# A change to a kernel

A Trainium2 kernel in raw Bass. Each change is traced through the code before it is run; then its result is given, and at the end why.

## The inputs

From the reference program:

~~~python
D_MODEL = 1024
BATCH = 1
SEQ = 512
DEPTH = 1
HEAD_DIM = 64
DSA_HEADS = 8
DIFF_HEADS = 4
DIFF_DIM = 64
IDX_HEADS = 8
IDX_DIM = 64
TOPK_MAX = 256
D_FF = 4 * D_MODEL
ROPE_THETA = 10000.0
EPS = 1e-6
Q_BLOCK = 128
NEG = -1e30
DSA_W = DSA_HEADS * HEAD_DIM
DIFF_W = DIFF_HEADS * 2 * DIFF_DIM
MIX_W = DSA_W + DIFF_W
IN_SIZES = (DSA_W, DSA_W, DSA_W,
            IDX_HEADS * IDX_DIM, IDX_DIM, IDX_HEADS,
            DIFF_W, DIFF_W, DIFF_W)
IN_COLS = int(sum(IN_SIZES))
SPLIT_POINTS = tuple(int(v) for v in np.cumsum(IN_SIZES)[:-1])
f32 = jnp.float32
N_HEADS_ATTN = 8
N_KV_HEADS = 2
HEAD_DIM_ATTN = 64
ATTN_GROUP = N_HEADS_ATTN // N_KV_HEADS
WINDOW = 128
ATTN_BLOCK = WINDOW
N_REL_BUCKETS = 32
REL_MAX_DISTANCE = 128
N_HEADS_MLSTM = 4
HEAD_DIM_MLSTM = 128
MLSTM_CHUNK = 64
CONV_WIDTH = 5
ATTN_Q_W = N_HEADS_ATTN * HEAD_DIM_ATTN
ATTN_KV_W = N_KV_HEADS * HEAD_DIM_ATTN
MLSTM_W = N_HEADS_MLSTM * HEAD_DIM_MLSTM
MLSTM_GATE_W = 2 * 2 * N_HEADS_MLSTM
def setup_inputs(seed=0):
    out = dict(first_inputs(seed))
    for name, value in second_inputs(seed + 1).items():
        if name != "x":
            out[name + "_2"] = value
    return out
def setup_inputs(seed=0):
    import zlib
    import numpy as np
    out = dict(_drawn_inputs(seed))
    spreads = {}
    factors = {'g_post_mix': 2.721,
     'g_pre_mlp': 2.857,
     'g_post_mlp': 2.903,
     'lambda_q1': 8.0,
     'norm1_g_2': 8.0,
     'attn_q_gain_2': 8.0,
     'attn_k_gain_2': 8.0,
     'attn_sink_2': 8.0,
     'rel_bias_table_2': 2.926,
     'mlstm_conv_b_2': 64.0,
     'mlstm_out_gain_2': 8.0,
     'merge_b_2': 8.0,
     'norm2_g_2': 4.714,
     'b_router_group_2': 5.27,
     'b_router_expert_2': 7.163}
    for name, (base, spread) in spreads.items():
        noise = np.random.default_rng([zlib.crc32(name.encode()), seed]).standard_normal(out[name].shape)
        drawn = base * np.exp(spread * noise) if base else spread * noise
        out[name] = __import__('jax').numpy.asarray(drawn.astype(out[name].dtype))
    for name, factor in factors.items():
        out[name] = (out[name] * factor).astype(out[name].dtype)
    return out
~~~

## The kernel

This version passes the check below. Parts that the changes do not touch are left out, as marked.

~~~python
import math
from contextlib import ExitStack
import numpy as np
import concourse.bass as bass
from concourse import mybir
F32 = mybir.dt.float32
I32 = mybir.dt.int32
ALU = mybir.AluOpType
ACT = mybir.ActivationFunctionType
AX = mybir.AxisListType
P = 128
D = 1024
SEQ = 512
NT = SEQ // P
KT = D // P
HD = 64
# ... lines 17 to 26 left out
DM = 128
MROWS = 36
# ... lines 29 to 74 left out
for at, m in enumerate(LOADS[N_PLACES:]):
# ... lines 76 to 79 left out
QA2, KVA2, QM, KM, VM, OM, GM, MG = 0, 512, 768, 1280, 1792, 2304, 2816, 2832
def build(nc, io, out):
    ctx = ExitStack()
    with ctx:
# ... lines 84 to 87 left out
        ps = ctx.enter_context(nc.psum_tensor("ps", [P, 8, 512], F32))
        W = sb("W", [P, 8 * 4096 + 8 * 516])
        ring = [W[:, s * 4096:(s + 1) * 4096] for s in range(2)]
        R = W[:, 2 * 4096:6 * 4096]
        x = W[:, 6 * 4096:7 * 4096].rearrange("p (i d) -> p i d", i=NT)
        hT = W[:, 7 * 4096:8 * 4096].rearrange("p (k t) -> p k t", k=KT)
        mix = sb("mix", [P, NT, D])
# ... lines 95 to 104 left out
        stage = sb("stage", [P, 2, D])
# ... lines 106 to 160 left out
        vext = R[:, 4096:6160].rearrange("p (i h e) -> p i h e", i=NT, h=4)
        sigT = R[:, 6160:8208].rearrange("p (c t) -> p c t", c=4)
        bias = R[:, 8208:11280].rearrange("p (h t) -> p h t", h=8)
        qT = R[:, 11280:13328].rearrange("p (c t) -> p c t", c=4)
        kdup = R[:, 13328:14352].rearrange("p (g t) -> p g t", g=2)
        va2 = mix[:, 3, 512:1024].rearrange("p (i c) -> p i c", i=NT)
# ... lines 167 to 170 left out
        convin = cbuf[:, :].rearrange("p (c t) -> p c t", c=8)
        merged = cbuf[:, 0:4096].rearrange("p (c t) -> p c t", c=8)
        def gate_view(c):
            base = cbuf if c < 2 else R
            return base[:, 2048 * (c % 2):2048 * (c % 2 + 1)].rearrange("p (j t) -> p j t", j=4)
# ... lines 176 to 187 left out
        WO_BSUM = ("M4", "M3", "M7", "M1", "M6")
        WO_FINAL = (19, 20, 21, 22)
        def wo_b(k, c):
            return ring_view(C_WO2 + c, KT, 512)[:, 4 * k:4 * k + 4, :]
        side_h = [parts(x[:, n, :]) for n in range(4)]
# ... lines 193 to 203 stand in the diff
        lfw = gw[2].rearrange("p (q i c) -> p q i c", q=3, i=NT)
        rows = yT[0:MROWS, 0:4, :]
        one_row = yT[0:MROWS, 4, :]
# ... lines 207 to 210 left out
        colsb = gw[3].rearrange("p (q i r) -> p q i r", q=3, i=NT)
# ... lines 212 to 295 left out
        C_UP = len(chunks)
# ... lines 297 to 304 stand in the diff
            return ring[c % 2][:, 0:k * n].rearrange("p (k n) -> p k n", k=k)
        def gates_view(c):
            return ring_view(c, KT, 272)[:, :, 256:272]
# ... lines 308 to 315 left out
        ring_load = [sem(f"ring_load{s}") for s in range(2)]
        branch_load, aside_load = sem("branch_load"), sem("aside_load")
        up_prod, up_kept, up_read, u_out = sem("up_prod"), sem("up_kept"), sem("up_read"), sem("u_out")
        w_sums, t_sums = sem("w_sums"), sem("t_sums")
        down_prod, down_kept, down_read = sem("down_prod"), sem("down_kept"), sem("down_read")
# ... lines 321 to 323 left out
        turn_src, turn_done, turn_evac = sem("turn_src"), sem("turn_done"), sem("turn_evac")
# ... lines 325 to 338 left out
        vext_done, va2_done, sig_done = sem("vext_done"), sem("va2_done"), sem("sig_done")
        sq_done, ssb_done, hstd_done, qkn_done, kdup_done = (
            sem("sq_done"), sem("ssb_done"), sem("hstd_done"), sem("qkn_done"), sem("kdup_done"))
# ... lines 342 to 344 left out
        grow_done, grow_evac, scan_done, gcol_done, acol_ready, em_ready = (
            sem("grow_done"), sem("grow_evac"), sem("scan_done"), sem("gcol_done"), sem("acol_ready"),
            sem("em_ready"))
# ... lines 348 to 352 left out
        side_prod, side_kept, side_read = sem("side_prod"), sem("side_kept"), sem("side_read")
# ... lines 354 to 374 left out
        G1 = [("rope", 0, c, qiT[:, c, :]) for c in range(4)]
# ... lines 376 to 390 left out
            return (BESIDE1 + a // 2, a % 2) if a < 24 else None
# ... lines 392 to 402 stand in the diff
            return list(enumerate(IDX))[n:n + 4] if n >= 0 else []
        diffs, topks = [], []
        for i in range(NT):
            w = (i + 1) * P
            cm = cmask[:, 512 - w:512]
            for h in range(4):
                maps = [(qdT[64 * c:64 * c + 64, h, i * P:(i + 1) * P], kdT[64 * c:64 * c + 64, h, 0:w], cm)
                        for c in range(2)]
                diffs.append(dict(maps=maps, w=w, k0=0, v=vd, vc=(h * P, (h + 1) * P), oc=(h * P, (h + 1) * P),
                                  kind="diff", tile=i, h=h, g=i, dc=16 * i + 2 * h, last=h == 3, scale=HD ** -0.5))
# ... lines 413 to 438 left out
# ... lines 439 to 445 stand in the diff
            if it_[1] != ASIDE:
                chunk_done[it_[1]] = (proj_done, g + 1)
# ... lines 448 to 454 stand in the diff
# ... lines 455 to 461 left out
        def down_count(n, name):
            return DOWN_ORDER.index((n, name)) + 1
        def up_view(c):
            if c < 2:
                return R[:, 4096 * (3 - c):4096 * (4 - c)].rearrange("p (k n) -> p k n", k=KT)
# ... lines 467 to 473 stand in the diff
        def up_bank_free(c, name):
            p = PRODUCTS.index(name)
# ... lines 476 to 479 left out
# ... lines 480 to 490 stand in the diff
# ... lines 491 to 499 left out
        def turned_by(n, i):
            if n in (T_MIX, T_MLP):
                return 8 + sum(len(turned_halves(a)) for a, _ in TURNS1[:TURNS1.index((n, i)) + 1])
            return {T_PRE: 0, T_N1: 20, T_BR: 28, T_N2: 32}[n] + len(turned_halves(n)) * (i + 1)
# ... lines 504 to 518 left out
        def _(sp):
# ... lines 520 to 559 left out
            for n in range(2, 8):
# ... lines 561 to 563 left out
                sp.dma_start(up_view(n), up_cols(slice(n * 512, (n + 1) * 512))).then_inc(ring_load[(C_UP + n) % 2], 16)
            for n in range(8):
                half, q = n // 4, n % 4
                load(C_DOWN + n, io["w_down"][0][q * 1024:(q + 1) * 1024, half * 512:(half + 1) * 512]
# ... lines 568 to 576 stand in the diff
# ... lines 577 to 582 left out
            def fixed(m):
                src = by_place if m // 3 < 2 and m % 3 < 2 else source
                sp.dma_start(weights(m), src[m % 3][m // 3]).then_inc(piece_load[m], 16)
            for half in range(2):
# ... lines 587 to 598 left out
# ... lines 599 to 605 stand in the diff
                    fixed(1)
                    fixed(2)
            for half in range(2):
# ... lines 609 to 615 stand in the diff
            sp.wait_ge(t_sums, 45)
            sp.wait_ge(y_done, 18 + 2 * WO.index("M3"))
# ... lines 618 to 679 left out
        def _(pool):
# ... lines 681 to 716 left out
            def side_h_sum(n, a, b):
# ... lines 718 to 757 stand in the diff
                               ).then_inc(gb_load, 16)
            def out_sum(name, a, b, op):
                pool.tensor_tensor(wo_bsum[name], a, b, op).then_inc(w_sums, 1)
# ... lines 761 to 846 left out
        def _(pe):
# ... lines 848 to 854 left out
            def turn(n, tiles=range(NT)):
                for i in tiles:
                    src = mix if n in (T_MIX, T_BR) else x if n == T_N2 else None
                    if n == T_N2:
                        pe.wait_ge(x_ready, WO_FINAL[i])
                    elif n in NORM:
                        pe.wait_ge(turn_src, 4 * NORM[n] + i + 1)
                    elif n == T_MIX:
                        pe.wait_ge(o_evac, i + 1)
                    else:
                        pe.wait_ge(mnorm_done, i + 1)
                    for half in turned_halves(n):
                        b = turn_bank(n, i, half)
                        take(b)
                        for k in range(4):
                            f = (4 * half + k) * P
                            t = src[:, i, f:f + P] if src is not None else stage[:, i % 2, f:f + P]
                            ins = pe.transpose(ps[:, b, k * P:(k + 1) * P], t, ident[:, :])
                        ins.then_inc(turn_done, 1)
                        turns[0] += 1
                        free_when[b] = (last_taken, half + 1) if (n, i) == (T_N2, NT - 1) else (turn_evac, turns[0])
# ... lines 876 to 880 left out
            def group(bank, wait, value):
                take(bank)
                free_when[bank] = (wait, value)
# ... lines 884 to 1108 left out
            for part in (down_lower, down_p7, down_p4):
                for n in (6, 7):
                    part(n)
            for name in PRODUCTS:
# ... lines 1113 to 1119 stand in the diff
                group(b, hstd_done, q)
                pe.matmul(ps[:, b, :], ones[:, :], stage[:, 0, (q % 2) * 512:(q % 2) * 512 + 512],
                          start=True, stop=True).then_inc(ssb_done, 1)
# ... lines 1123 to 1130 left out
            def gate_columns():
                pe.wait_ge(scan_done, 1)
                take(3)
                for q, row in enumerate(COL_ROWS):
                    for i in range(NT):
                        n = q * NT + i
                        ins = pe.transpose(ps[:, 3, n * MROWS:(n + 1) * MROWS], rows[0:MROWS, row, i * P:(i + 1) * P],
                                           ident[0:MROWS, 0:MROWS])
                ins.then_inc(gcol_done, 1)
                free_when[3] = (em_ready, 1)
            def dense(n):
                kind, c, j = G2[n]
# ... lines 1143 to 1145 left out
                if kind == "knorm":
                    group(bank, qkn_done, 1)
# ... lines 1148 to 1164 stand in the diff
                    for t in range(2):
# ... lines 1166 to 1170 left out
            def side_product(n):
                c, name = n // 7, PRODUCTS[n % 7]
# ... lines 1173 to 1179 stand in the diff
                elif name == "P5":
                    lhs, rhs = w_s[0], side_h[0]
                    pe.wait_ge(w_sums, 64 + 4 * c + 1)
                    pe.wait_ge(t_sums, 37)
                    group(bank, side_kept, 2 * c + 2)
                else:
                    if name == "P2":
                        lhs, rhs = wv[:, 4:8, 0:256], hT[:, 4:8, 0:256]
# ... lines 1188 to 1191 left out
                    elif name == "P3":
                        lhs, rhs = w_s[2], hT[:, 4:8, 256:512]
                        pe.wait_ge(w_sums, 64 + 4 * c + 3)
                    elif name == "P7":
                        lhs, rhs = w_s[0], side_h[2]
                        pe.wait_ge(w_sums, 64 + 4 * c + 4)
                        pe.wait_ge(t_sums, 39)
                    else:
# ... lines 1200 to 1214 stand in the diff
                for q in range(2):
# ... lines 1216 to 1220 left out
            def spread_roots(pair, banks):
                pe.wait_ge(pair_roots, pair + 1)
                for q, bank in enumerate(banks):
                    group(bank, qkn_done, 2 * pair + q + 2)
                    for i in range(NT):
                        for h in range(2):
                            at = 16 * pair + 8 * q + 2 * i + h
# ... lines 1228 to 1241 stand in the diff
                h, dr = r // 2, r % 2
                group(4, wexp_done, 7 * (r + 1))
# ... lines 1244 to 1264 left out
            def window_pairs():
# ... lines 1266 to 1292 left out
                for a in range(len(PAIRS) + 3):
# ... lines 1294 to 1303 left out
                    if a == 1:
                        spread_roots(1, (6, 7))
            window_pairs()
# ... lines 1307 to 1319 stand in the diff
                side_product(next(following))
                num(r)
                if r % 2:
# ... lines 1323 to 1335 stand in the diff
                c = C_MERGE + 4 + half
                pe.wait_ge(turn_evac, turned_by(T_BR, NT - 1))
# ... lines 1338 to 1351 left out
            def wo_product(name, halves=range(2), chain=None):
                n = WO.index(name)
                lhs = wo_asum[name] if name in wo_asum else wo_a[0][0] if name == "M3" else wo_a[1][1]
                if name in wo_bsum:
                    rhs = wo_bsum[name]
                    pe.wait_ge(w_sums, 97 + WO_BSUM.index(name))
                else:
                    c = 1 if name == "M5" else 0
                    rhs = wo_b(c, c)
                    pe.wait_ge(ring_load[(C_WO2 + c) % 2], 16 * ((C_WO2 + c) // 2 + 1))
                if name in wo_asum:
                    pe.wait_ge(t_sums, 41 + WO_ASUM.index(name))
# ... lines 1364 to 1533 left out
        def _(act):
# ... lines 1535 to 1679 left out
            def silu(c):
                act.wait_ge(conv_done, c + 1)
                act.activation(qkT[:, c, :], qkT[:, c, :], ACT.Silu, bias=convb[:, c:c + 1]).then_inc(qk_ready, 1)
            def head_std():
                act.wait_ge(ssb_done, 1)
                act.activation(stage[:, 1, 512:1024], ps[:, 1, :], ACT.Sqrt,
                               bias=epsc[:, 0:1], scale=1.0 / HD).then_inc(hstd_done, 1)
# ... lines 1687 to 1694 left out
            def side_keep(n):
                c, name = n // 7, PRODUCTS[n % 7]
                if name not in ("P1", "P5"):
                    return
                first = name == "P1"
# ... lines 1700 to 1707 stand in the diff
                g = n + len(G1)
# ... lines 1709 to 1718 stand in the diff
                    act.activation(va2[:, 2 * c:2 * c + 2, :], src[:, 0:288].rearrange("p (t n) -> p t n", t=2)[:, :, 0:P],
                                   ACT.Copy).then_inc(va2_done, 1)
                    if c == 1:
                        fv = G[:, :, :].rearrange("p i (d k h) -> p k i d h", d=2, k=2)[:, 1]
                        lv = [lfw[:, q, :, :].rearrange("p i (d h) -> p i d h", d=2) for q in range(3)]
# ... lines 1724 to 1743 stand in the diff
# ... lines 1744 to 1752 left out
                def take_turned(p):
                    for un in PAIRS[p]:
# ... lines 1755 to 1759 left out
                        act.activation(pT[un["h"] // 4][:, 0:w // P, hh],
                                       ps[:, 2 + u % 2, 0:w].rearrange("p (k t) -> p k t", t=P), ACT.Copy).then_inc(pt_ready, 1)
                for a in range(len(PAIRS) + 3):
                    if 0 <= a - 2 < len(PAIRS):
# ... lines 1764 to 1778 stand in the diff
            act.wait_ge(pv_done, N_UNITS1 + NT)
            act.wait_ge(acol_ready, 1)
            def weights_out(r):
# ... lines 1782 to 1785 left out
                for j in range(NT):
# ... lines 1787 to 1790 left out
                    if lo < hi:
                        act.activation(E[:, r % 2, j, lo:hi], ps[:, 4, lo:hi], ACT.Exp, bias=a_col
# ... lines 1793 to 1817 stand in the diff
                    act.activation(stage[:, 0, (a % 2) * 512:(a % 2) * 512 + 512], mix[:, a, 512:1024], ACT.Square
                                   ).then_inc(o_sq, 1)
                if a >= 1:
                    act.wait_ge(o_ss, NT + a)
# ... lines 1822 to 1835 stand in the diff
                act.wait_ge(logits_done, t + 1)
                act.activation(lgT[:, t * P:(t + 1) * P], ps[0:64 + NG + NE, 5 + 2 * (t % 2), 0:P], ACT.Copy).then_inc(route_act, 1)
# ... lines 1838 to 1920 left out
        def _(dve):
# ... lines 1922 to 2081 left out
                        dve.tensor_scalar(nm[:, m:m + 1], mx[:, m:m + 1], -un["scale"], None, ALU.mult
                                          ).then_inc(negmax, 1)
# ... lines 2084 to 2134 left out
            def wide(v):
                return v.rearrange("p (a b) -> p a b", a=2)
# ... lines 2137 to 2240 left out
                dve.tensor_tensor(ptb[:, 1, :], both, bank["P3"], ALU.add).then_inc(up_read, 1)
# ... lines 2242 to 2251 left out
                dve.tensor_tensor(ptb[:, 0, :], acc, bank["P4"], ALU.subtract).then_inc(up_read, 1)
# ... lines 2253 to 2277 left out
                    dve.tensor_tensor(col_[1], wide(both), wide(ps[:, DOWN_BANK["P3"], :]), ALU.add).then_inc(down_read, 1)
# ... lines 2279 to 2293 left out
                    dve.tensor_tensor(col_[2], wide(acc), wide(ps[:, DOWN_BANK["P4"], :]), ALU.subtract).then_inc(down_read, 1)
# ... lines 2295 to 2302 left out
            dve.memset(vext[:, :, :, DM:DM + 1], 1.0).then_inc(vone_done, 1)
            for a in (0, 514):
# ... lines 2305 to 2311 stand in the diff
                for h in range(2):
                    r = slice(64 * h, 64 * h + 64)
                    ins = dve.scalar_tensor_tensor(out=kdup[r, h, :], in0=ps[r, bank, :], scalar=gqk[r, 1:2],
                                                   in1=rs[r, :], op0=ALU.mult, op1=ALU.mult)
                ins.then_inc(qkn_done, 1)
# ... lines 2317 to 2319 left out
            def query_norm(c, bank):
                dve.wait_ge(roots_spread, c + 1)
                dve.scalar_tensor_tensor(out=qT[:, c, :], in0=qT[:, c, :], scalar=gqk[:, 0:1], in1=ps[:, bank, :],
                                         op0=ALU.mult, op1=ALU.mult).then_inc(qkn_done, 1)
            def dense(n):
                kind, _, c = G2[n]
                g = n + len(G1)
                bank = bank2(g)
                if kind == "va2":
                    dve.wait_ge(proj_done, g + 1)
                    gbb = gateb[:, :].unsqueeze(1).broadcast_to([P, 2, 16])
# ... lines 2331 to 2337 stand in the diff
                    gv = G[:, :, :].rearrange("p i (d k h) -> p k i d h", d=2, k=2)
# ... lines 2339 to 2342 left out
                    for dr in range(2):
                        dve.tensor_copy(GL[:, 0, :, 32 * dr:32 * dr + 4], gv[:, 0, :, dr, :])
# ... lines 2345 to 2351 stand in the diff
                    if w == 0:
                        then(dve.tensor_scalar(acc, tap, convw[:, at, 0:1], None, ALU.mult))
                    else:
                        ins = dve.scalar_tensor_tensor(out=acc, in0=tap, scalar=convw[:, at, w:w + 1], in1=acc,
                                                       op0=ALU.mult, op1=ALU.add)
                        if w < CONV - 1:
                            then(ins)
                        else:
                            ins.then_inc(conv_done, 1)
            def gate_scans():
                for q in range(2):
                    dve.wait_ge(grow_done, q + 1)
                    dve.tensor_copy(rows[:, q, :], ps[0:MROWS, q, :]).then_inc(grow_evac, 1)
                dve.wait_ge(grow_evac, 2)
                order = ((slice(0, 4), slice(None)), (slice(32, 36), slice(None, None, -1)))
                for pr, fr in order:
                    ins = dve.tensor_tensor_scan(rows[pr, 2, fr], one_row[pr, fr], rows[pr, 1, fr], 0.0, ALU.mult, ALU.add)
                then(ins)
                then(dve.tensor_tensor(rows[:, 0, :], rows[:, 0, :], rows[:, 2, :], ALU.subtract))
                for pr, fr in order:
                    ins = dve.tensor_tensor_scan(rows[pr, 3, fr], zero_row[pr, fr], rows[pr, 0, fr], 0.0, ALU.add, ALU.max)
                then(ins)
                then(dve.tensor_tensor(rows[:, 1, :], rows[:, 2, :], rows[:, 3, :], ALU.add))
                dve.tensor_scalar(rows[:, 3, :], rows[:, 3, :], -1.0, None, ALU.mult).then_inc(scan_done, 1)
            def gate_cols():
                dve.wait_ge(gcol_done, 1)
                dve.tensor_copy(colsb[:, 0:3:2, :, :], ps[:, 3, 0:3 * NT * MROWS]
                                .rearrange("p (q i r) -> p q i r", q=3, i=NT)[:, 0:3:2]).then_inc(acol_ready, 1)
# ... lines 2380 to 2394 stand in the diff
                        dve.wait_ge(side_read, at)
                    dve.tensor_tensor(acc_, first, bank, ALU.add).then_inc(side_read, 1)
                    dve.wait_ge(side_read, at + 2)
# ... lines 2398 to 2420 stand in the diff
                    for un in PAIRS[p]:
# ... lines 2422 to 2433 left out
                for a in range(len(PAIRS) + 3):
# ... lines 2435 to 2437 left out
                        pair_recip(1)
# ... lines 2439 to 2446 stand in the diff
                        query_norm(2, 6)
                        query_norm(3, 7)
# ... lines 2449 to 2469 left out
            def head_sum(r):
# ... lines 2471 to 2479 left out
                for b_ in range(2):
# ... lines 2481 to 2487 left out
                    else:
                        then(ins)
                        ins = dve.tensor_tensor(dst, dst, tmp, ALU.add)
# ... lines 2491 to 2498 stand in the diff
# ... lines 2499 to 2504 left out
            for a in range(NT + 1):
# ... lines 2506 to 2510 left out
                if a >= 1:
# ... lines 2512 to 2514 left out
# ... lines 2515 to 2526 stand in the diff
# ... lines 2527 to 2716 left out
                dve.tensor_copy(hidT, ps[:, 6, 0:256].rearrange("p (k t) -> p k t", k=4)).then_inc(ex["hT"], 1)
# ... lines 2718 to 2765 left out
def kernel(**inputs):
# ... lines 2767 to 2771 left out
    for name, a in {**given, **shape_constants()}.items():
        arrays[f"in_{name}"] = a
        io[name] = nc.dram_tensor(f"in_{name}", a.shape, mybir.dt.from_np(a.dtype), kind="ExternalInput").ap()
# ... lines 2775 to 2778 left out
~~~

## The check

Each version is built for the chip and then run in the instruction-level simulator with its race detector on. The run must end, and the outputs must be finite and agree with the reference within bounds. A version can fail by a data race, a semaphore race, a deadlock, NaN or inf, wrong values, a read of memory that it has not written, or a refusal by the build. The simulator fills memory that was never written with NaN and refuses most reads of bytes that still belong to an earlier tile.

## Change 1, to the kernel above

~~~diff
--- before.py
+++ after.py
@@ -193,11 +193,21 @@
         early_w = [parts(flat(ptb[:, :, :])), parts(flat(yT[:, 6:8, :]))]
         gate_w = [[parts(flat(smb[:, 2 * n:2 * n + 2, :])) for n in range(2)] + [parts(flat(yT[:, 4:6, :]))],
                   [parts(R[:, 10256 + 1024 * n:11280 + 1024 * n]) for n in range(3)]]
-        side_tmp = [[mix[:, 0, 512:1024], mix[:, 1, 512:1024], mix[:, 2, 512:1024], mix[:, 0, 0:512]]]
-        side_tmp += 3 * [[stage[:, 0, 0:512], stage[:, 1, 0:512], stage[:, 0, 512:1024], stage[:, 1, 512:1024]]]
+        side_tmp = 3 * [[mix[:, 0, 512:1024], mix[:, 1, 512:1024], mix[:, 2, 512:1024], mix[:, 0, 0:512]]]
+        side_tmp += 2 * [[stage[:, 1, 0:512], stage[:, 1, 512:1024], stage[:, 0, 0:512], stage[:, 0, 512:1024]]]
         side_tmp += 2 * [[yT[:, 0, :], yT[:, 1, :], yT[:, 2, :], R[:, 15376:15888]]]
         side_tmp += 2 * [[R[:, 8208 + 512 * n:8720 + 512 * n] for n in range(4)]]
-        side_out = [qT, convin[:, 0:4, 2:514], convin[:, 4:8, 2:514], sigT] + [gate_view(c) for c in range(4)]
+        side_out = [convin[:, 0:4, 2:514], convin[:, 4:8, 2:514], qT, None, sigT] + [gate_view(c) for c in range(4)]
+        def side_quarter(c, a, t):
+            if c == 3:
+                return vext[:, 2 * t:2 * t + 2, 2 * a:2 * a + 2, 0:DM]
+            return side_out[c][:, 2 * a:2 * a + 2, 256 * t:256 * t + 256]
+        def side_shape(c, v):
+            if c == 3:
+                return v.rearrange("p (j h e) -> p j h e", j=2, h=2)
+            return v.rearrange("p (j t) -> p j t", j=2)
+        def early_sums(c):
+            return c < 5
         gw = [gb[:, a:b] for a, b in ((0, 64), (64, 352), (352, 448), (448, 880))]
         G = gw[0].rearrange("p (i c) -> p i c", i=NT)
         GL = gw[1].rearrange("p (q i r) -> p q i r", q=2, i=NT)
@@ -297,8 +307,8 @@
         C_DOWN = C_UP + 8
         C_P2 = C_DOWN + 8
         chunks2 = [cols_of(w2, a, n) for a, n in
-                   ((VM, 512), (KVA2, 256), (QA2, 512), (QM, 512), (KM, 512), (OM, 512))]
-        C_SIDE = C_P2 + 2
+                   ((KVA2, 256), (QM, 512), (KM, 512), (QA2, 512), (VM, 512), (OM, 512))]
+        C_SIDE = C_P2 + 1
         C_MERGE = C_P2 + len(chunks2)
         C_WO2 = C_MERGE + 6
         def ring_view(c, k, n):
@@ -392,11 +402,10 @@
         def group_over(a):
             return piece(a)[0] if a >= 0 and piece(a) and piece(a)[1] else None
         b = C_P2
-        G2 = [("vm", b, i) for i in range(NT)]
-        C_GATES = b + 1
-        G2 += [("knorm", b + 1, 0), ("va2", b + 1, 0), ("va2", b + 1, 1)]
+        C_GATES = b
+        G2 = [("va2", b, 0), ("va2", b, 1), ("knorm", b, 0)]
         def bank2(g):
-            return 4 + (g - len(G1)) % 4
+            return (6, 7, 2)[g - len(G1)]
         IDX = [(i, h) for i in range(1, NT) for h in range(8)]
         def idx_part(g):
             n = 4 * (g - N_IDX_FROM)
@@ -439,7 +448,7 @@
         PAIRS = [(units[u], units[u + 1]) for u in range(N_UNITS1, len(units), 2)]
         def beside(a):
             steps = len(PAIRS) + 3
-            return range(7 + 21 * a // steps, 7 + 21 * (a + 1) // steps)
+            return range(21 + 14 * a // steps, 21 + 14 * (a + 1) // steps)
         MAPS = m
         chunk_done = {}
         for g, it_ in enumerate(G1 + G2):
@@ -448,7 +457,7 @@
         for half in range(2):
             chunk_done[C_WO + half] = (y_done, 7 + half)
             chunk_done[C_MERGE + 4 + half] = (y_done, 8 + 4 * (half + 1))
-        for c in range(8):
+        for c in range(9):
             chunk_done[C_SIDE + c] = (side_prod, 7 * (c + 1))
         PRODUCTS = ("P1", "P2", "P5", "P6", "P3", "P7", "P4")
         UP_ORDER = [(c, name) for c in range(2) for name in PRODUCTS[:2]]
@@ -467,7 +476,7 @@
             return ring_view(C_UP + c, KT, 512)
         for q in range(8):
             chunk_done[C_UP + q] = (up_prod, up_count(q, "P4"))
-            chunk_done[C_DOWN + q] = (down_prod, down_count(q, "P4" if q != 6 else "P3"))
+            chunk_done[C_DOWN + q] = (down_prod, down_count(q, "P4" if q < 6 else "P3"))
         READ_BY = dict(P2=1, P6=2, P3=4, P7=5, P5=6, P4=7)
         def up_bank(c, name):
             return (7 * c + PRODUCTS.index(name)) % 8
@@ -480,11 +489,11 @@
             return up_read, 7 * (c - 1) + READ_BY[PRODUCTS[p - 1]]
         SIDE_READ = dict(P2=1, P6=2, P3=4, P7=5, P4=7)
         def side_bank(n):
-            if n < 7:
+            if n < 21:
                 return 4 + n % 4
-            return 4 + n % 2 if n < 28 else 5 if n < 42 else 4 + (n - 42) % 4
+            return 4 + n % 2 if n < 35 else 5 if n < 49 else 4 + (n - 49) % 4
         X_KEPT = [48 if i == 1 else 32 for i in range(NT)]
-        CONV_AFTER = {11: 0, 12: 1, 14: 2, 15: 3, 18: 4, 19: 5, 20: 6, 21: 7}
+        CONV_AFTER = {4: 0, 6: 1, 8: 2, 10: 3, 12: 4, 13: 5, 15: 6, 17: 7}
         DOWN_BANK = dict(P1=0, P2=1, P5=2, P6=3, P3=4, P7=5, P4=6)
         T_PRE, T_MIX, T_MLP, T_N1, T_BR, T_N2 = range(6)
         NORM = {T_PRE: 0, T_MLP: 1, T_N1: 2, T_N2: 3}
@@ -568,9 +577,12 @@
                      .rearrange("(k p) c -> p k c", p=P))
             sp.wait_ge(w_sums, 32 + 4 * 7)
             for n, src in enumerate(chunks2):
+                if n == 1:
+                    sp.wait_ge(w_sums, 32 + 4 * 8)
                 load(C_P2 + n, src)
                 if C_P2 + n == C_GATES:
                     sp.dma_start(gates_view(C_GATES), cols_of(w2, GM, 16)).then_inc(aside_load, 16)
+                if n == 1:
                     sp.wait_ge(turn_src, 4 * NORM[T_N1] + NT)
                     for i in range(NT):
                         sp.dma_start(x_dram[i * P:(i + 1) * P, :], x[:, i, :]).then_inc(x_load[i], 16)
@@ -599,7 +611,7 @@
                 if half == 0:
                     sp.wait_ge(turn_evac, turned_by(T_BR, NT - 1))
                     fixed(0)
-                    sp.wait_ge(side_read, 56)
+                    sp.wait_ge(side_read, 63)
                     for i in range(NT):
                         sp.wait_ge(x_load[i], X_KEPT[i])
                         sp.dma_start(x[:, i, :], x_dram[i * P:(i + 1) * P, :]).then_inc(x_load[i], 16)
@@ -609,7 +621,7 @@
                 load(C_WO2 + half, cols_of(io["w_out_2"][0], 512 * half, 512))
             sp.wait_ge(y_done, 18 + 2 * WO.index("M4"))
             fixed(6)
-            sp.wait_ge(w_sums, 101)
+            sp.wait_ge(w_sums, 105)
             sp.wait_ge(y_done, 18 + 2 * WO.index("M5"))
             fixed(3)
             fixed(4)
@@ -718,40 +730,50 @@
                 pool.wait_ge(x_load[n], X_KEPT[n])
                 pool.tensor_tensor(side_h[n], a, b, ALU.subtract).then_inc(t_sums, 1)
                 pool.wait_ge(t_sums, 37 + n)
-            def side_w_sums(c):
+            def side_w_sums(c, part):
                 wv = ring_view(C_SIDE + c, KT, 512)
                 a11, a12, a21, a22 = (wv[:, 4 * k:4 * k + 4, 256 * n:256 * n + 256] for n in range(2) for k in range(2))
-                s1_, s2_, s4_ = early_w + [a12] if c < 4 else gate_w[(c - 4) // 3]
-                pool.wait_ge(ring_load[(C_SIDE + c) % 2], 16 * ((C_SIDE + c) // 2 + 1))
-                if c not in (0, 4, 7):
-                    pool.wait_ge(side_prod, 7 * c - 1)
-                pool.tensor_tensor(s1_, a21, a22, ALU.add).then_inc(w_sums, 1)
-                pool.wait_ge(w_sums, 64 + 4 * c + 1)
-                pool.tensor_tensor(s2_, s1_, a11, ALU.subtract).then_inc(w_sums, 1)
-                pool.wait_ge(w_sums, 64 + 4 * c + 2)
-                if c < 4:
-                    pool.wait_ge(side_prod, 7 * c + 2)
-                pool.tensor_tensor(s4_, a12, s2_, ALU.subtract).then_inc(w_sums, 1)
-                pool.wait_ge(side_prod, 7 * c + 3)
-                pool.tensor_tensor(s1_, a11, a21, ALU.subtract).then_inc(w_sums, 1)
-                pool.wait_ge(w_sums, 64 + 4 * c + 4)
+                s1_, s2_, s4_ = early_w + [a12] if early_sums(c) else gate_w[(c - 5) // 3]
+                if part == 0:
+                    pool.wait_ge(ring_load[(C_SIDE + c) % 2], 16 * ((C_SIDE + c) // 2 + 1))
+                    if c not in (0, 5, 8):
+                        pool.wait_ge(side_prod, 7 * c - 1)
+                    pool.tensor_tensor(s1_, a21, a22, ALU.add).then_inc(w_sums, 1)
+                    pool.wait_ge(w_sums, 64 + 4 * c + 1)
+                    pool.tensor_tensor(s2_, s1_, a11, ALU.subtract).then_inc(w_sums, 1)
+                    pool.wait_ge(w_sums, 64 + 4 * c + 2)
+                elif part == 1:
+                    if early_sums(c):
+                        pool.wait_ge(side_prod, 7 * c + 2)
+                    pool.tensor_tensor(s4_, a12, s2_, ALU.subtract).then_inc(w_sums, 1)
+                else:
+                    pool.wait_ge(side_prod, 7 * c + 3)
+                    pool.tensor_tensor(s1_, a11, a21, ALU.subtract).then_inc(w_sums, 1)
+                    pool.wait_ge(w_sums, 64 + 4 * c + 4)
             b11, b12, b21, b22 = (hT[:, 4 * k:4 * k + 4, 256 * t:256 * t + 256] for k in range(2) for t in range(2))
+            pool.wait_ge(turn_src, 4 * NORM[T_N1] + NT)
+            side_w_sums(0, 0)
             pool.wait_ge(turn_evac, turned_by(T_N1, NT - 1))
             side_h_sum(0, b12, b11)
             side_h_sum(1, b22, side_h[0])
+            side_w_sums(0, 1)
             side_h_sum(2, b22, b12)
+            side_w_sums(0, 2)
             side_h_sum(3, side_h[1], b21)
-            for c in range(4):
-                side_w_sums(c)
+            for c in range(1, 5):
+                for part in range(3):
+                    side_w_sums(c, part)
             pool.wait_ge(pv_done, N_UNITS1 + NT)
             pool.wait_ge(scan_done, 1)
-            for c in range(4, 7):
-                side_w_sums(c)
+            for c in range(5, 8):
+                for part in range(3):
+                    side_w_sums(c, part)
             pool.wait_ge(num_done, 8)
             pool.wait_ge(wexp_done, 56)
-            side_w_sums(7)
+            for part in range(3):
+                side_w_sums(8, part)
             pool.wait_ge(hsum_done, 8)
-            pool.wait_ge(side_prod, 48)
+            pool.wait_ge(side_prod, 55)
             pool.dma_start(row_gain, io["norm2_g_2"][0].rearrange("(p k) -> p k", k=KT)).then_inc(gb_load, 16)
             for dst, name in ((wr[:, :, 0:NG], "w_router_group_2"), (wr[:, :, NG:NG + NE], "w_router_expert_2")):
                 pool.dma_start(dst, io[name][0].rearrange("(k p) e -> p k e", p=P), allow_slow_non_contiguous=True
@@ -1113,7 +1135,6 @@
                 free_when[DOWN_BANK[name]] = (down_kept, 2) if name == "P1" else (down_read, 7 + READ_BY[name])
             free_when[7] = (up_read, 56)
             turn(T_N1, [0, 1])
-            count = dict(vm=0)
             def norm_sums(q):
                 pe.wait_ge(sq_done, q)
                 b = q % 4
@@ -1148,17 +1169,6 @@
                     for k in range(KT):
                         ins = pe.matmul(ps[:, bank, :], kv_view(c)[:, k, j * P:(j + 1) * P], hT[:, k, :],
                                         start=(k == 0), stop=(k == KT - 1))
-                elif kind == "vm":
-                    if j == 1:
-                        turn(T_N1, [2])
-                    if j == 2:
-                        turn(T_N1, [3])
-                    pe.wait_ge(turn_evac, turned_by(T_N1, j))
-                    count["vm"] += 1
-                    group(bank, vext_done, count["vm"])
-                    for k in range(KT):
-                        ins = pe.matmul(ps[:, bank, :], hT[:, k, j * P:(j + 1) * P], ring_view(c, KT, 512)[:, k, :],
-                                        start=(k == 0), stop=(k == KT - 1))
                 else:
                     pe.wait_ge(aside_load, 32)
                     group(bank, va2_done, j + 1)
@@ -1173,7 +1183,7 @@
                 bank = side_bank(n)
                 use_chunk(C_SIDE + c)
                 wv = ring_view(C_SIDE + c, KT, 512)
-                w_s = early_w + [wv[:, 4:8, 0:256]] if c < 4 else gate_w[(c - 4) // 3]
+                w_s = early_w + [wv[:, 4:8, 0:256]] if early_sums(c) else gate_w[(c - 5) // 3]
                 if name == "P1":
                     lhs, rhs = wv[:, 0:4, 0:256], hT[:, 0:4, 0:256]
                     group(bank, side_kept, 2 * c + 1)
@@ -1200,15 +1210,13 @@
                         lhs, rhs = wv[:, 4:8, 256:512], side_h[3]
                         pe.wait_ge(t_sums, 40)
                     group(bank, side_read, 7 * c + SIDE_READ[name])
+                if c == 3:
+                    lhs, rhs = rhs, lhs
                 for j in range(2):
                     for k in range(4):
                         ins = pe.matmul(ps[:, bank, 256 * j:256 * j + 256], lhs[:, k, j * P:(j + 1) * P], rhs[:, k, :],
                                         start=(j == 0 and k == 0), stop=(j == 1 and k == 3))
                 ins.then_inc(side_prod, 1)
-            for n in range(len(G2)):
-                dense(n)
-                if n == NT + 1:
-                    norm_sums(1)
             def pair_sums(pair, bank):
                 pe.wait_ge(sq_done, 2 * pair + 3)
                 group(bank, hstd_done, pair + 2)
@@ -1228,14 +1236,28 @@
                             ins = pe.matmul(ps[64 * h:64 * h + 64, bank, i * P:(i + 1) * P],
                                             hrs[:, at:at + 1].broadcast_to([P, 64]), ident[:, :], start=True, stop=True)
                     ins.then_inc(roots_spread, 1)
+            pe.wait_ge(turn_evac, turned_by(T_N1, 1))
             side_product(0)
+            side_product(1)
+            turn(T_N1, [2])
+            dense(0)
+            turn(T_N1, [3])
+            pe.wait_ge(turn_evac, turned_by(T_N1, NT - 1))
+            dense(1)
+            dense(2)
+            side_product(2)
+            norm_sums(1)
+            for n in range(3, 7):
+                side_product(n)
             gate_rows_out()
-            for n in range(1, 6):
+            for n in range(7, 14):
+                side_product(n)
+            gate_columns()
+            for n in range(14, 20):
                 side_product(n)
             pair_sums(0, 2)
-            side_product(6)
-            spread_roots(0, (7, 2))
-            gate_columns()
+            side_product(20)
+            spread_roots(0, (5, 2))
             pe.wait_ge(kdup_done, 2)
             pe.wait_ge(va2_done, 2)
             def bcast_m(r):
@@ -1307,13 +1329,12 @@
             pe.wait_ge(qk_ready, 8)
             pe.wait_ge(acol_ready, 1)
             pe.wait_ge(em_ready, 1)
-            pe.wait_ge(vext_done, 4)
             pe.wait_ge(vone_done, 1)
             bcast_m(0)
-            side_product(28)
+            side_product(35)
             qk(0)
-            side_product(29)
-            following = iter(range(30, 42))
+            side_product(36)
+            following = iter(range(37, 49))
             for r in range(8):
                 if r < 7:
                     bcast_m(r + 1)
@@ -1323,13 +1344,13 @@
                     side_product(next(following))
                     if r < 7:
                         qk(r // 2 + 1)
-            for n in range(42, 49):
+            for n in range(49, 56):
                 side_product(n)
             turn(T_BR, [0, 1])
-            for n in (49, 50):
+            for n in (56, 57):
                 side_product(n)
             turn(T_BR, [2, 3])
-            for n in range(51, 56):
+            for n in range(58, 63):
                 side_product(n)
             bo = 0
             for half in range(2):
@@ -1700,8 +1721,6 @@
                 act.wait_ge(side_prod, n + 1)
                 if c:
                     act.wait_ge(side_read, 7 * (c - 1) + (2 if first else 6))
-                if n == 7:
-                    act.wait_ge(ssb_done, 3)
                 act.activation(side_tmp[c][0 if first else 1], ps[:, side_bank(n), :], ACT.Copy).then_inc(side_kept, 1)
             def dense(n):
                 kind, _, c = G2[n]
@@ -1709,10 +1728,7 @@
                 bank = bank2(g)
                 src = ps[:, bank, :]
                 act.wait_ge(proj_done, g + 1)
-                if kind == "vm":
-                    act.activation(vext[:, c, :, 0:DM], src.rearrange("p (h e) -> p h e", h=4), ACT.Copy
-                                   ).then_inc(vext_done, 1)
-                elif kind == "knorm":
+                if kind == "knorm":
                     head_square(1, src)
                 else:
                     act.wait_ge(gates_raw, c + 1)
@@ -1724,20 +1740,28 @@
                         then(act.activation(lv[0], fv, ACT.Abs))
                         then(act.activation(lv[1], lv[0], ACT.Exp, scale=-1.0))
                         act.activation(lv[2], lv[1], ACT.Ln, bias=1.0).then_inc(gate_abs, 1)
-                        return
-                    head_std()
-                    act.wait_ge(qkn_done, 1)
-                    act.activation(kdup[64:128, 0, :], kdup[0:64, 0, :], ACT.Copy).then_inc(kdup_done, 1)
-                    act.activation(kdup[0:64, 1, :], kdup[64:128, 1, :], ACT.Copy).then_inc(kdup_done, 1)
+            side_keep(0)
             for n in range(len(G2)):
                 dense(n)
-            side_keep(0)
             side_keep(2)
-            act.wait_ge(side_read, SIDE_READ["P3"])
+            head_std()
+            act.wait_ge(qkn_done, 1)
+            act.activation(kdup[64:128, 0, :], kdup[0:64, 0, :], ACT.Copy).then_inc(kdup_done, 1)
+            act.activation(kdup[0:64, 1, :], kdup[64:128, 1, :], ACT.Copy).then_inc(kdup_done, 1)
+            for n in range(7, 20):
+                side_keep(n)
+                if n == 14:
+                    act.wait_ge(acol_ready, 1)
+                    act.activation(colsb[:, 1, :, :],
+                                   ps[:, 3, NT * MROWS:2 * NT * MROWS].rearrange("p (i r) -> p i r", i=NT),
+                                   ACT.Exp, scale=-1.0).then_inc(em_ready, 1)
+                if n - 2 in CONV_AFTER:
+                    silu(CONV_AFTER[n - 2])
+            act.wait_ge(side_read, 14 + SIDE_READ["P3"])
             for q in (2, 3):
                 head_square(q, qT[:, q - 2, :])
             pair_std(0, 2)
-            act.wait_ge(side_read, SIDE_READ["P4"])
+            act.wait_ge(side_read, 14 + SIDE_READ["P4"])
             for q in (4, 5):
                 head_square(q, qT[:, q - 2, :])
             def window_pairs():
@@ -1764,15 +1788,8 @@
                         take_turned(a - 2)
                     if a < len(PAIRS):
                         exps(a)
-                    if a == 0:
-                        act.wait_ge(acol_ready, 1)
-                        act.activation(colsb[:, 1, :, :],
-                                       ps[:, 3, NT * MROWS:2 * NT * MROWS].rearrange("p (i r) -> p i r", i=NT),
-                                       ACT.Exp, scale=-1.0).then_inc(em_ready, 1)
                     for n in beside(a):
                         side_keep(n)
-                        if n - 2 in CONV_AFTER:
-                            silu(CONV_AFTER[n - 2])
                     if a == 0:
                         pair_std(1, 7)
             window_pairs()
@@ -1793,25 +1810,25 @@
                                        ).then_inc(wexp_done, 1)
             def gate_sigmoids(c, upper):
                 half, br_ = c // 2, c % 2
-                act.wait_ge(side_read, 28 + 7 * c + (7 if upper else 4))
+                act.wait_ge(side_read, 35 + 7 * c + (7 if upper else 4))
                 for j in ((2, 3) if upper else (0, 1)):
                     b_ = 8 * br_ + 4 * half + j
                     act.activation(gate_view(c)[:, j, :], gate_view(c)[:, j, :], ACT.Sigmoid, bias=mergeb[:, b_:b_ + 1]
                                    ).then_inc(gate_sig, 1)
-            side_keep(28)
+            side_keep(35)
             weights_out(0)
-            following = iter(range(30, 42))
+            following = iter(range(37, 49))
             for r in range(8):
                 if r < 7:
                     weights_out(r + 1)
                 for _ in range(1 + r % 2):
                     side_keep(next(following))
-            act.wait_ge(side_read, 28)
+            act.wait_ge(side_read, 35)
             act.activation(sigT[:, :, :], sigT[:, :, :], ACT.Sigmoid).then_inc(sig_done, 1)
             act.wait_ge(hsum_done, 8)
             for a in range(NT + 1):
                 if a == 2:
-                    side_keep(42)
+                    side_keep(49)
                 if a < NT:
                     if a >= 2:
                         act.wait_ge(o_ss, NT + a - 1)
@@ -1822,14 +1839,14 @@
                     at = 16 + 4 * (a - 1)
                     act.activation(hstd[:, at:at + 4], hss[:, at:at + 4], ACT.Sqrt, bias=epsc[:, 0:1], scale=1.0 / DM
                                    ).then_inc(o_std, 1)
-            side_keep(44)
+            side_keep(51)
             for c in range(2):
                 gate_sigmoids(c, False)
                 gate_sigmoids(c, True)
             for c in (2, 3):
                 if c == 3:
-                    side_keep(49)
-                    side_keep(51)
+                    side_keep(56)
+                    side_keep(58)
                 gate_sigmoids(c, False)
                 gate_sigmoids(c, True)
             def logits_copy(t):
@@ -2305,7 +2322,7 @@
                 dve.memset(convin[:, :, a:a + 2], 0.0)
             then(dve.tensor_scalar(gqk[:, 0:1], gqk[:, 0:1], HD ** -0.5, None, ALU.mult))
             def key_norm():
-                bank = bank2(NT + len(G1))
+                bank = bank2(2 + len(G1))
                 dve.wait_ge(hstd_done, 1)
                 rs = stage[:, 1, 512:1024]
                 then(dve.reciprocal(rs, rs))
@@ -2331,7 +2348,6 @@
                     dve.tensor_tensor(G[:, 2 * c:2 * c + 2, :], ps[:, bank, 0:288].rearrange("p (t n) -> p t n", t=2)[:, :, P:144],
                                       gbb, ALU.add).then_inc(gates_raw, 1)
                     if c == 0:
-                        key_norm()
                         return
                     dve.wait_ge(gates_raw, 2)
                     dve.wait_ge(const_ready, 3)
@@ -2345,7 +2361,7 @@
                         ins = dve.tensor_copy(GL[:, 1, :, 32 * dr:32 * dr + 4], lv[0][:, :, dr, :])
                     ins.then_inc(gate_rows, 1)
             def conv(at):
-                dve.wait_ge(side_read, 7 + 7 * (at // 4) + SIDE_READ["P4" if at % 4 > 1 else "P3"])
+                dve.wait_ge(side_read, 7 * (at // 4) + SIDE_READ["P4" if at % 4 > 1 else "P3"])
                 acc = qkT[:, at, :]
                 for w in range(CONV):
                     tap = convin[:, at, w:w + 512]
@@ -2380,15 +2396,16 @@
             def side_post(n):
                 c, name = n // 7, PRODUCTS[n % 7]
                 first, fifth, acc_, both_ = side_tmp[c]
-                out_ = side_out[c]
                 bank = ps[:, side_bank(n), :]
+                def quarter(a, t, left, op):
+                    dve.tensor_tensor(side_quarter(c, a, t), side_shape(c, left), side_shape(c, bank), op).then_inc(side_read, 1)
                 at = 7 * c
                 if name in ("P1", "P5"):
                     return
                 dve.wait_ge(side_prod, n + 1)
                 if name == "P2":
                     dve.wait_ge(side_kept, 2 * c + 1)
-                    dve.tensor_tensor(out_[:, 0:2, 0:256], wide(first), wide(bank), ALU.add).then_inc(side_read, 1)
+                    quarter(0, 0, first, ALU.add)
                 elif name == "P6":
                     dve.wait_ge(side_kept, 2 * c + 2)
                     if c:
@@ -2398,23 +2415,30 @@
                     dve.tensor_tensor(both_, acc_, fifth, ALU.add).then_inc(side_read, 1)
                 elif name == "P3":
                     dve.wait_ge(side_read, at + 3)
-                    dve.tensor_tensor(out_[:, 0:2, 256:512], wide(both_), wide(bank), ALU.add).then_inc(side_read, 1)
+                    quarter(0, 1, both_, ALU.add)
                 elif name == "P7":
                     dve.tensor_tensor(acc_, acc_, bank, ALU.add).then_inc(side_read, 1)
                     dve.wait_ge(side_read, at + 5)
-                    dve.tensor_tensor(out_[:, 2:4, 256:512], wide(acc_), wide(fifth), ALU.add).then_inc(side_read, 1)
+                    dve.tensor_tensor(side_quarter(c, 1, 1), side_shape(c, acc_), side_shape(c, fifth), ALU.add).then_inc(side_read, 1)
                 else:
-                    dve.tensor_tensor(out_[:, 2:4, 0:256], wide(acc_), wide(bank), ALU.subtract).then_inc(side_read, 1)
-            for n in range(len(G2)):
-                dense(n)
-            gate_scans()
-            for n in range(6):
+                    quarter(1, 0, acc_, ALU.subtract)
+            side_post(1)
+            dense(0)
+            dense(1)
+            side_post(3)
+            key_norm()
+            for n in range(4, 20):
                 side_post(n)
+                if n in CONV_AFTER:
+                    conv(CONV_AFTER[n])
+                if n == 6:
+                    gate_scans()
+                if n == 13:
+                    gate_cols()
             pair_recip(0)
-            side_post(6)
-            query_norm(0, 7)
+            side_post(20)
+            query_norm(0, 5)
             query_norm(1, 2)
-            gate_cols()
             dve.wait_ge(bias_load, 16)
             def window_pairs():
                 def scores(p):
@@ -2439,8 +2463,6 @@
                     if a:
                         for n in beside(a - 1):
                             side_post(n)
-                            if n in CONV_AFTER:
-                                conv(CONV_AFTER[n])
                     if a < len(PAIRS):
                         normalize(PAIRS[a])
                     if a == 1:
@@ -2491,8 +2513,8 @@
                         if b_ == 1:
                             ins.then_inc(hsum_done, 1)
             masked_m(0)
-            side_post(29)
-            following = iter(range(30, 42))
+            side_post(36)
+            following = iter(range(37, 49))
             for r in range(8):
                 weigh(r)
                 if r < 7:
@@ -2515,12 +2537,12 @@
                     then(dve.reciprocal(hrs[:, at:at + 4], hstd[:, at:at + 4]))
                     mv = mix[:, i, 512:1024].rearrange("p (h e) -> p h e", h=4)
                     dve.tensor_tensor(mv, mv, bc(hrs[:, at:at + 4], DM), ALU.mult).then_inc(mnorm_done, 1)
-            for n in range(42, 49):
+            for n in range(49, 56):
                 side_post(n)
             dve.wait_ge(sig_done, 1)
             for i in range(NT):
                 take_turned(T_BR, i)
-            for n in range(49, 56):
+            for n in range(56, 63):
                 side_post(n)
             for half in range(2):
                 for j in range(4):
~~~

### Trace

1. The hunks in order:
 - Buffers: `side_tmp`/`side_out` are re-tabled for nine chunks (c=3 goes to `vext`). `side_quarter`, `side_shape` and `early_sums` are new.
 - Chunk order becomes KVA2, QM, KM, QA2, VM, OM; `C_SIDE = C_P2 + 1`.
 - `G2` has three items, with banks (6, 7, 2).
 - `beside` covers n=21..34; `chunk_done` gains a ninth side entry, and chunk C_DOWN+7 is released at P3.
 - `side_bank` and `CONV_AFTER` are shifted.
 - SP: `w_sums` 64 is waited before the second chunk; `side_read` 56→63; `w_sums` 101→105.
 - Pool: `side_w_sums` is split into parts, for nine chunks.
 - PE: "vm" is removed, operands are swapped for c=3, the early products are interleaved, and the `vext_done` wait is removed.
 - ACT and DVE: reordered to match; counts shifted by 7.

2. Is c=3 the right layout? With the swap, `lhs[:, k, j*P:(j+1)*P]` takes 128 tokens and `rhs[:, k, :]` takes 256 weight columns. The bank then holds [token, j·256 + column]. `side_shape` reads it as j=2, h=2, e=128, and `side_quarter` writes `vext[:, 2t:2t+2, 2a:2a+2, 0:DM]`: token half t, head half a. For P2 (a=0, t=0) that is tiles 0–1, heads 0–1. The seven products only become their transposes, so the sums hold.

3. The removed `pe.wait_ge(vext_done, 4)`: who orders `num` after vext? `bcast_m(0)` does `group(4, ...)`. Bank 4 was last taken by n=34 (P4 of c=4), which set `free_when[4]` to `side_read` 28+7=35. The last vext quarter is count 28 on that same DVE-only semaphore, so the take covers it.

4. Start order against deadlock. PE issues products 0 and 1 (banks 4, 5), turn 2, dense 0 (6), turn 3, dense 1 (7), dense 2 (2), product 2 (6, after `va2_done` 1). ACT runs `side_keep(0)`, three denses, then `side_keep(2)`. DVE runs `side_post(1)`, two denses, `side_post(3)`, `key_norm`. Product 0 needs no Pool sum; Pool part 1 needs `side_prod` 2, which products 0 and 1 give; part 2 needs 3, given by P5 after `w_sums` 65 and `t_sums` 37. `head_std` waits for `norm_sums(1)`, which follows product 2. No cycle shows in the printed lines. The T_N1 banks and the earlier ACT/DVE evacuation are left out.

5. Convolutions. conv(0) after n=4 waits `side_read` 4 (P3, just issued); conv(4) after n=12 waits 11; conv(6) after n=15 waits 14; conv(7) after n=17 waits 14. All are already issued by DVE. ACT does silu(4) at n=14 and silu(7) at n=19, each after the corresponding conv. `gate_cols` at DVE n=13 needs PE `gate_columns`, issued right after product 13; ACT waits for `acol_ready` at n=14. It closes.

6. Stage reuse. The old `if n == 7: act.wait_ge(ssb_done, 3)` is gone. For c=3 ACT first writes `stage[:, 1, 0:512]`, which the pair squares (stage 0) do not use. DVE writes `acc_`, now `stage[:, 0, 0:512]`, at n=24, after `side_kept` 8, which ACT raises at n=23. `pair_std(1, 7)` at a=0 lies earlier on ACT unless `beside(0)` reaches 23, which would need five steps or fewer. The body of `pair_std` is left out, but it reads the bank that the second pair's sums fill.

7. Banks for `spread_roots(0, (5, 2))`: bank 5 was last used by n=17 (P6, `side_read` 16), bank 2 by `pair_sums` (`hstd_done` 2). Product 21 takes bank 5 only after `qkn_done` 2. Fine.

8. C_DOWN+7 released at P3: the second load now also waits for `w_sums` 64, the last down sum, mirroring chunk 6 with 60. The loop `for part in (down_lower, down_p7, down_p4): for n in (6, 7)` treats both alike. The down operands are left out, so no fault is shown here.

9. Count `w_sums`. Before side work it stands at 64. Each `side_w_sums` chunk adds four: part 0 two, part 1 one, part 2 one. Formerly eight chunks gave 64+32=96; now c=0..8 gives 64+36=100. The output sums come afterwards: `pool.tensor_tensor(wo_bsum[name], a, b, op).then_inc(w_sums, 1)`, in `WO_BSUM = ("M4", "M3", "M7", "M1", "M6")`. They formerly brought 97..101 and now bring 101..105. The SP hunk agrees: 101 became 105.

10. Is every other reader of this count shifted? `wo_product` holds `pe.wait_ge(w_sums, 97 + WO_BSUM.index(name))`, and it stands outside every hunk. The values needed are 101 (M4), 102 (M3), 103 (M7), 104 (M1), 105 (M6). The values waited for are 97, 98, 99, 100, 101. Chunk 8's own four sums bring 97..100, so the first four waits pass before any `wo_bsum` is written, and M6's passes on M4's sum.

11. Does another wait order those reads? Names in `wo_asum` also wait for `t_sums` 41 plus an index. M3 takes `lhs = wo_a[0][0]` and is not among them, so its own wait for `wo_bsum["M3"]` is only `w_sums` 98. M4 falls to `wo_a[1][1]` if it too is outside `wo_asum`. The `ring_load` wait is in the `else` branch, for names without a sum. Nothing in M3's printed lines ties PE's read to Pool's write. The Trainium skill's overview says engines run in parallel and meet only through semaphores. The order in WO and Pool's output block is left out, so an earlier product waiting on a later Pool sum might cover it indirectly.

12. Could this show as a semaphore race instead? From 65 on, `w_sums` has one incrementing engine, Pool, in order. The wait is simply too low, so what is unordered is the memory: PE reading `wo_bsum` against Pool writing it. Stale sums would also give wrong values, but the race detector meets the access first.

13. Weighing: layout, banks, early interleave and convolutions close on printed lines. The unshifted base 97 in `wo_product`, while Pool's side sums grew by four, leaves PE's read of `wo_bsum` unordered with Pool's write. The forecast is a data race there, with a small remainder for an indirect order in the left-out lines.

Verdict before the run: it fails with a data race (chance of passing: 6 in 100).

### Result

The version deadlocked.

~~~text
DeadlockException: Deadlock detected!
simulate(): machine quiescent with 7 timeline(s) still parked — deadlock:
  The program has branches, so an instruction said to be still to come may never run.
  Core 0: PE is stuck at I-4589 (EventSemaphore, just before kernel.py:1268): qk_ready (Sem163) is 7 and must be >= 8. Everything found on this core that adds to it has run; ACT I-7771 (Activation, kernel.py:1703) is the last in program order.
  Core 0: PL is stuck at I-954 (TensorTensor, kernel.py:751): side_prod (Sem195) is 35 and must be >= 38. PE I-4604 (Matmult, kernel.py:1217) would add 1, but comes 14 instructions after I-4589, where PE is stuck; 27 more instructions would add to it.
  Core 0: DVE is stuck at I-10561 (TensorTensor, kernel.py:2482): mb_done (Sem185) is 0 and must be >= 1. PE I-4594 (Matmult, kernel.py:1268) would add 1, but comes 5 instructions after I-4589, where PE is stuck; 7 more instructions would add to it.
  Core 0: SP is stuck at I-151 (DMACopy, kernel.py:536): side_prod (Sem195) is 35 and must be >= 42. PE I-4604 (Matmult, kernel.py:1217) would add 1, but comes 14 instructions after I-4589, where PE is stuck; 27 more instructions would add to it.
  Core 0: ACT is stuck at I-7967 (EventSemaphore, just before kernel.py:1724): side_prod (Sem195) is 35 and must be >= 36. PE I-4604 (Matmult, kernel.py:1217) would add 1, but comes 14 instructions after I-4589, where PE is stuck; 27 more instructions would add to it.
~~~

## Trying a fix

PE stops before I-4589 because `qk_ready` is 7 and 8 is needed. Only ACT's `silu` adds to it in the printed code, once per channel block. The new `CONV_AFTER` has eight keys: 4, 6, 8, 10, 12, 13, 15, 17. ACT tests `n - 2 in CONV_AFTER` in `for n in range(7, 20)`, so it tests only 5 to 17 and never reaches key 4. `silu(0)` is never issued, although DVE does issue `conv(0)` after `side_post(4)`. The other four parked timelines shown need PE increments behind that wait; two of the seven are not listed. The loop must start at 6, where `side_keep(6)` returns at once as P4. Steps 9 and 10 also hold: nine chunks bring `w_sums` to 100, so `wo_product` needs base 101.

~~~diff
--- before.py
+++ after.py
@@ -1376,5 +1376,5 @@
                 if name in wo_bsum:
                     rhs = wo_bsum[name]
-                    pe.wait_ge(w_sums, 97 + WO_BSUM.index(name))
+                    pe.wait_ge(w_sums, 101 + WO_BSUM.index(name))
                 else:
                     c = 1 if name == "M5" else 0
@@ -1749,5 +1749,5 @@
             act.activation(kdup[64:128, 0, :], kdup[0:64, 0, :], ACT.Copy).then_inc(kdup_done, 1)
             act.activation(kdup[0:64, 1, :], kdup[64:128, 1, :], ACT.Copy).then_inc(kdup_done, 1)
-            for n in range(7, 20):
+            for n in range(6, 20):
                 side_keep(n)
                 if n == 14:
~~~

`silu(0)` waits for `conv_done` 1, which DVE raises after `side_post(4)` and `key_norm`; ACT's `head_std` comes earlier, so no cycle forms, and `qk_ready` reaches 8. The base 101 makes each output product that reads a `wo_bsum` sum wait for its own sum, up to 105, as SP already expects. The remaining risk lies behind the deadlock: left-out Pool or SP lines may carry a `w_sums` count that was not shifted, or reused `stage` and bank space may race. Passing is more likely than not. Chance of passing: 77 in 100.

The patched version passed the check.

The run confirms that both edits together pass the check; the patched version was not run on a chip. The edit to ACT's loop, `range(6, 20)`, cures the hang by issuing the missing `silu(0)` and gives up no part of the change. The new base 101 restores the order that each product reading a `wo_bsum` sum needs. The run does not prove that base 97 would have raced. The printed lines show no other place to mend.

## Why change 1 failed

The deciding rule, that a wait is met only by increments the program issues, comes from the code and the message. Before the change the smallest key was 11 and `beside` ran n from 7 to 27, so all eight keys matched. A chip would hang too: the Trainium skill's page on debugging hangs names unsatisfiable semaphore waits as a cause.

The trace in hindsight. Step 5 went wrong. It says "ACT does silu(4) at n=14 and silu(7) at n=19, each after the corresponding conv", then "It closes." Only a middle and a last call were tried; the first trip, n = 7, was not, and the calls were not counted against the printed `pe.wait_ge(qk_ready, 8)`. Step 13 repeats the error where it says the convolutions close on printed lines.

Step 4 found no cycle, which was true of what it looked at, but this hang is a missing increment, not a cycle.

Step 6 says `beside(0)` reaches 23 with "five steps or fewer". It needs 14 // steps to be at least 3, so four or fewer.

The stale base in steps 9 to 11 is a second fault by the count. The failing run never got there, since Pool stopped in chunk 5, so the race itself was never seen. The patched version does not have it. Ranking it first ignored that PE meets `qk_ready` earlier.

To carry over. When a change re-keys a table such as `CONV_AFTER` and moves the loop that looks it up with an offset, list every key the loop hits on each engine, the first one included. Compare the number of increments with the value the consumer waits for.
